# A change to a kernel

A Trainium2 kernel in raw Bass. Each change is traced through the code before it is run; then its result is given, and at the end why.

## The inputs

From the reference program:

~~~python
D_MODEL = 1024
BATCH = 1
SEQ = 256
DEPTH = 1
DEC_BATCH = 8
DEC_SEQ = 16
PAST_LEN = 256
CHUNK = 64
Q_BLOCK = 128
N_MEM = 256
H_MLA = 8
Q_LORA = 256
KV_LORA = 128
NOPE_DIM = 64
ROPE_DIM = 32
V_DIM = 64
ROPE_THETA = 10000.0
MLA_SCALE = (NOPE_DIM + ROPE_DIM) ** -0.5
H_FOX = 8
HD_FOX = 64
FOX_SCALE = HD_FOX ** -0.5
FORGET_BIAS_INIT = 3.0
H_MEM = 4
HD_MEM = 128
MEM_SCALE = HD_MEM ** -0.5
N_BRANCH = 3
N_EXPERTS = 64
TOP_K = 8
N_GROUPS = 8
TOPK_GROUPS = 4
D_EXPERT = 256
D_SHARED = 256
ROUTED_SCALE = 2.5
ALPHA = (2 * DEPTH) ** 0.25
BETA = (8 * DEPTH) ** -0.25
NORM_EPS = 1e-5
NEG_INF = -1e30
IN_WIDTHS = (Q_LORA, KV_LORA, ROPE_DIM, H_FOX * HD_FOX, H_FOX * HD_FOX, H_FOX * HD_FOX, H_FOX,
             H_MEM * HD_MEM, N_BRANCH * D_MODEL)
D_IN = sum(IN_WIDTHS)
kernel_name = "hybrid_mla_fox_memory_moe_stream_step"
~~~

The reference program's inputs, by name, type and shape:

~~~text
x_prompt: float32 [1, 256, 1024]
x_sample: float32 [8, 16, 1024]
mem_prompt: float32 [1, 256, 1024]
cache_mla_latent: float32 [1, 8, 256, 128]
cache_mla_krope: float32 [1, 8, 256, 32]
cache_fox_k: float32 [1, 8, 256, 8, 64]
cache_fox_v: float32 [1, 8, 256, 8, 64]
cache_fox_logf: float32 [1, 8, 256, 8]
cache_mem_k: float32 [1, 8, 256, 4, 128]
cache_mem_v: float32 [1, 8, 256, 4, 128]
ln1_g: float32 [1, 1024]
ln1_b: float32 [1, 1024]
w_in: float32 [1, 1024, 5544]
b_f: float32 [1, 8]
q_norm_g: float32 [1, 256]
w_q_up: float32 [1, 256, 768]
kv_norm_g: float32 [1, 128]
w_kv_up: float32 [1, 128, 1024]
w_mem_k: float32 [1, 1024, 512]
w_mem_v: float32 [1, 1024, 512]
w_br_mla: float32 [1, 512, 1024]
w_br_fox: float32 [1, 512, 1024]
w_br_mem: float32 [1, 512, 1024]
w_out: float32 [1, 1024, 1024]
ln2_g: float32 [1, 1024]
ln2_b: float32 [1, 1024]
w_router: float32 [1, 1024, 64]
router_bias: float32 [1, 64]
w_e_gate: float32 [1, 64, 1024, 256]
w_e_up: float32 [1, 64, 1024, 256]
w_e_down: float32 [1, 64, 256, 1024]
w_s_gate: float32 [1, 1024, 256]
w_s_up: float32 [1, 1024, 256]
w_s_down: float32 [1, 256, 1024]
~~~

## The kernel

This version passes the check below. Parts that the changes do not touch are left out, as marked.

~~~python
from contextlib import ExitStack
import numpy as np
import concourse.bass as bass
from concourse import mybir
F32 = mybir.dt.float32
I32 = mybir.dt.int32
ALU = mybir.AluOpType
ACT = mybir.ActivationFunctionType
AX = mybir.AxisListType.X
P = 128
D = 1024
KD = D // P
SEQ, NB, NQ, PAST, NMEM = 256, 8, 16, 256, 256
TT = 3
T = TT * P
H, HM = 8, 4
QL, KVL, RD, ND = 256, 128, 32, 64
CHUNK = 64
E, TOPK, NG, TG = 64, 8, 8, 4
FE = 256
CAP = 64
PAIRS = E // 2
CHUNK_CAP = 32
MORE = 92
FIXED = PAIRS + 1
LAST = PAIRS + MORE // 4
EARLY = PAIRS // 2 - 2
COLS = E + MORE + 16
ALPHA = 2.0 ** 0.25
EPS = 1e-5
NEG = -1e30
MLA_SCALE = float(96 ** -0.5)
FOX_SCALE = 0.125
MEM_SCALE = float(128 ** -0.5)
OFF = {}
# ... lines 36 to 39 left out
CST = {}
_c = 0
for _n, _w in (("ident", 128), ("tri", 128), ("ones", 256), ("blk", 128), ("strict", 128), ("causal", 128),
               ("wfox", 240), ("stack", 64), ("rope", 96), ("iota", MORE), ("tok", 3),
               ("oh", 8), ("eps", 1), ("unused", 1), ("chunks", 10), ("before", 64)):
    CST[_n] = (_c, _w)
    _c += _w
NCST = _c
NMASK = T + H * 256 + NB * P
MR = RD + 8
def constants():
# ... lines 51 to 61 left out
    def put(name, a):
        o, w = CST[name]
        c[:a.shape[0], o:o + w] = a
# ... lines 65 to 87 left out
    put("oh", oh)
    put("eps", np.full((P, 1), EPS))
    put("unused", 4096 + s)
    put("chunks", np.broadcast_to(CAP + CHUNK_CAP * np.arange(10), (P, 10)))
# ... lines 92 to 109 left out
    def both(name, col, n):
        w.append((name, 0, col, n))
        w.append((name, 4, col, n))
# ... lines 113 to 127 left out
def plan():
    U = units()
# ... lines 130 to 157 left out
    def load_keys(n):
        k, g, b = U[n][:3]
        if g != "s":
            return
        if k == "mla":
            s.append(("T", "clat", b))
        elif k == "fox":
            s.append(("T", "cfk", b, 0))
            s.append(("T", "cfk", b, 1))
        else:
            s.append(("T", "cmk", b, 0))
            s.append(("T", "cmk", b, 1))
    pieces = [(n, k) for n in range(6 * TT) for k in range(0, KD, 2)]
    def gate_piece():
        n, k = pieces.pop(0)
        s.append(("P", "g", n) if k == KD - 2 else ("gpiece", n, k))
# ... lines 174 to 206 left out
    for j in range(TT):
# ... lines 208 to 213 left out
        s.append(("ln1stats", j))
    s += [("T", "x1", 1, 0), ("T", "x1", 1, 1), ("ln1apply", TT - 1), ("V", "rt", 0), ("shpiece", 0)]
    s += [("T", "x1", TT - 1, 0), ("T", "x1", TT - 1, 1), ("V", "rt", 1), ("V", "router")]
    s += [("P", "sh", 0), ("shpiece", 1), ("P", "sh", 1), ("route",), ("V", "pos"), ("shpiece", 2), ("P", "sh", 2)]
    s += [("tables",), ("slots", 0), ("shpiece", 3), ("slots", 1), ("P", "sh", 3), ("shact",)]
# ... lines 219 to 224 left out
def build(nc, a, outs):
    U = units()
    PLAN = plan()
    WU = w_units()
    NW = 4
# ... lines 230 to 235 left out
    def done_at(*st):
        return pos_in[st] + 1
# ... lines 238 to 251 left out
    PROJ_STORES = 12
    first_of = {"lat": 0, "fk": 2, "fv": 4, "fq": 6, "mq": 8, "mk": 10, "mv": 12, "g": 14, "br": 26, "out": 32, "s_gate": 36, "s_up": 37, "s_down": 38}
    with ExitStack() as ctx:
        def region(name, cols):
            return ctx.enter_context(nc.sbuf_tensor(name, [P, cols], F32))
        def sem(name):
            return ctx.enter_context(nc.semaphore(name))
        class Space:
            def __init__(self, reg, cols, at=0):
                self.reg, self.cols, self.at = reg, cols, at
            def take(self, *shape):
                n = int(np.prod(shape))
                v = self.reg[:, self.at:self.at + n]
                self.at += n
                assert self.at <= self.cols, (self.at, self.cols)
                if len(shape) == 2:
                    v = v.rearrange("p (a b) -> p a b", b=shape[1])
                if len(shape) == 3:
                    v = v.rearrange("p (a b c) -> p a b c", b=shape[1], c=shape[2])
                return v
        cst = region("cst", NCST)
        lngb_cols, o_cols, y_cols, w_cols, a_cols, m_cols = 2048, 4608, 3072, NW * 2048, 24576, 2660
        lngb = region("lngb", lngb_cols)
        x_sb = region("x_sb", 3072)[:, :].rearrange("p (j d) -> p j d", j=TT)
        xT = region("xT", 3072)[:, :].rearrange("p (k t) -> p k t", k=KD)
        R_O = region("branch_out", o_cols)
        R_Y = region("merge", y_cols)
        R_W = region("weight_ring", w_cols)
        R_A = region("arena", a_cols)
        R_M = region("small", m_cols)
        idx = ctx.enter_context(nc.sbuf_tensor("idx", [P, 8], I32))
        table = ctx.enter_context(nc.sbuf_tensor("table", [1, 96], I32))
        def cc(name, rows=P):
            o, w = CST[name]
            return cst[0:rows, o:o + w]
# ... lines 287 to 290 left out
        A = Space(R_A, a_cols)
# ... lines 292 to 310 left out
        OE = Space(R_O, o_cols)
        mem_sb = OE.take(2, D)
        memT = OE.take(KD, 256)
        YE = Space(R_Y, y_cols)
# ... lines 315 to 320 left out
        B = Space(R_A, a_cols, late)
# ... lines 322 to 327 left out
        L = Space(lngb, lngb_cols)
# ... lines 329 to 334 left out
        Y = Space(R_Y, y_cols)
# ... lines 336 to 339 left out
        M = Space(R_M, m_cols)
# ... lines 341 to 345 left out
        ssq = M.take(6)
        rst = M.take(6)
        lft = M.take(4, 24)
        rt = M.take(3, 128)
        mark_fr = M.at
        FR = M.take(T)
        FX = M.take(256)
        LH = [M.take(256), Y.take(256)]
# ... lines 354 to 363 left out
        G = Space(R_M, m_cols, mark_fr)
# ... lines 365 to 367 left out
        N = Space(R_Y, y_cols)
# ... lines 369 to 373 left out
        TGP = R_W[:, 6144:6144 + TT * COLS * 3].rearrange("p (j x) -> p j x", j=TT)
# ... lines 375 to 386 left out
        XO = Space(R_O, o_cols)
# ... lines 388 to 397 left out
        SH = Space(R_O, o_cols, after_onehot)
# ... lines 399 to 406 left out
        gates_dram = nc.dram_tensor("gates", (6 * TT, P, 512), F32, kind="Internal").ap()
        x1_dram = nc.dram_tensor("x1_rows", (T, D), F32, kind="Internal").ap()
        ps = {r: [ctx.enter_context(nc.psum_tensor(f"ps_{r}{i}", [P, 512], F32)) for i in range(2)] for r in "PSTV"}
# ... lines 410 to 421 left out
        ln_loaded = sem("ln_loaded")
        stored = sem("stored")
        dve_step = sem("dve_step")
# ... lines 425 to 437 left out
        norm_ready = sem("norm_ready")
        lnv_ready = sem("lnv_ready")
        rstd1_ready = sem("rstd1_ready")
        x1_ready = sem("x1_ready")
        y_out = sem("y_out")
# ... lines 443 to 495 left out
        def rowblocks(m, k0, nk, c0, n):
            return m[k0 * P:(k0 + nk) * P, c0:c0 + n].rearrange("(k p) n -> p k n", p=P)
        def unit_stage(n):
            return U[n][4], U[n][5] // P
        def if_more(eng):
            eng.wait_ge(flag_ready, 1)
            n = eng.value_load(table[0:1, MORE:MORE + 1], min_val=0, max_val=MORE)
            return eng.If(n > 4)
        def strips(q, quad):
            return [(h * CHUNK_CAP, CHUNK_CAP, h) for h in range(4)] if quad else [(h * CAP, CAP, 2 * q + h) for h in range(2)]
        tiles = [ps["V"][0], ps["V"][1], ps["S"][1]]
# ... lines 507 to 523 left out
        def _(sp):
# ... lines 525 to 554 left out
            xs = [a["x_prompt"][0, 0:P], a["x_prompt"][0, P:2 * P], a["x_sample"].rearrange("b s d -> (b s) d")]
            sp.dma_start(x_sb[:, 0, :], xs[0]).then_inc(x_loaded[0], 16)
            sp.dma_start(ident, a["consts"][:, 0:P]).then_inc(ident_loaded, 16)
            w_load(sp, 0)
            w_load(sp, 1)
            for j in range(1, TT):
                sp.dma_start(x_sb[:, j, :], xs[j]).then_inc(x_loaded[j], 16)
            sp.dma_start(cst[:, P:NCST], a["consts"][:, P:NCST]).then_inc(cst_loaded, 16)
            w_load(sp, 2)
# ... lines 564 to 578 left out
            def wait_unit(kind, b, ring):
                n = next(i for i, u in enumerate(U) if u[:3] == (kind, "s", b))
                sp.wait_ge(done[ring], done_at("V", "o", n))
# ... lines 582 to 603 left out
            for n in range(first_of["br"], len(WU)):
# ... lines 605 to 607 left out
                if n == 29:
                    sp.wait_ge(done["V"], done_at("V", "b", 0, 0, 0))
                    sp.dma_start(lngb[:, 0:D], a["ln1_g"].to_broadcast([P, D])).then_inc(ln_loaded, 16)
                    sp.dma_start(lngb[:, D:2 * D], a["ln1_b"].to_broadcast([P, D])).then_inc(ln_loaded, 16)
            sp.wait_ge(free["T"], done_at("T", "y", 2, 1))
            sp.wait_ge(done["T"], done_at("T", "y", 2, 1))
            sp.dma_start(w_rt, rowblocks(a["w_router"][0], 0, KD, 0, E)).then_inc(router_loaded, 16)
            sp.dma_start(rb_b, a["router_bias"].to_broadcast([P, E])).then_inc(router_loaded, 16)
            sp.wait_ge(x1_ready, TT)
            sp.dma_start(x1_dram.rearrange("(j p) d -> p j d", p=P), x_sb).then_inc(x1_stored, 16)
            sp.dma_start(lngb[:, 0:D], a["ln2_g"].to_broadcast([P, D])).then_inc(ln2_loaded, 16)
            sp.dma_start(lngb[:, D:2 * D], a["ln2_b"].to_broadcast([P, D])).then_inc(ln2_loaded, 16)
            sp.wait_ge(done["P"], done_at("P", "sh", 3))
            sp.dma_start(tokens, a["consts"][:, NCST:NCST + T]).then_inc(tokens_loaded, 16)
# ... lines 622 to 630 left out
            for j in range(TT):
                sp.wait_ge(out_ready, j + 1)
                sp.dma_start(ys[j], x_sb[:, j, :]).then_inc(y_out, 16)
            sp.wait_ge(y_out, 16 * TT)
        def store_pair(eng, name, src):
            eng.dma_start(flat_out("p_" + name, 2), src[:, 0:2, :]).then_inc(stored, 16)
            eng.dma_start(flat_out("s_" + name, 1), src[:, 2:3, :]).then_inc(stored, 16)
        def flat_out(name, nj):
            o = outs[name]
            nd = len(o.shape)
            if nd == 4:
                return o.rearrange("o b s c -> (o b s) c").rearrange("(j p) c -> p j c", p=P)
            return o.rearrange("o b s h c -> (o b s) (h c)").rearrange("(j p) c -> p j c", p=P)
        @block.gpsimd
        def _(pool):
            pool.wait_ge(lat_ready, 1)
            store_pair(pool, "mla_latent", latn)
            store_pair(pool, "mla_krope", kr_rot)
            pool.wait_ge(logf_ready, 1)
            store_pair(pool, "fox_logf", lf_new)
            pool.wait_ge(free["P"], done_at("P", "fk", 2))
            store_pair(pool, "fox_k", fk_tok)
            pool.wait_ge(free["P"], done_at("P", "fv", 2))
            store_pair(pool, "fox_v", fv_tok)
            pool.wait_ge(free["P"], done_at("P", "mk", 1))
            pool.dma_start(flat_out("p_mem_k", 2), mk_tok).then_inc(stored, 16)
            pool.wait_ge(free["P"], done_at("P", "mv", 1))
            pool.dma_start(flat_out("p_mem_v", 2), mv_tok).then_inc(stored, 16)
            pool.wait_ge(stored, 16 * PROJ_STORES)
            pool.wait_ge(done["V"], done_at("V", "out", TT - 1, 1))
            nc.gpsimd.memset(TGP, 0.0).then_inc(tgp_cleared, 1)
            pool.wait_ge(tgp_cleared, 1)
            nc.gpsimd.memset(tgp[:, :, :, 2], -1.0).then_inc(tgp_cleared, 1)
            nc.gpsimd.memset(xg[0], 0.0).then_inc(xg_cleared, 1)
            nc.gpsimd.memset(back[1], 0.0).then_inc(back_ready, 1)
            pool.wait_ge(x1_stored, 16)
            pool.wait_ge(xg_cleared, 1)
            def gather(n, q):
                pool.wait_ge(idx_ready, n + 1)
                if not isinstance(n, int) or n >= 2:
                    pool.wait_ge(xg_turned, 2 * n - 2)
                pool.sem_inc(gathers_started, 1)
                pool.indirect_dma_start(xg[q], None, x1_dram, bass.IndirectOffsetOnAxis(ap=idx[:, q:q + 1], axis=0),
                                        bounds_check=T - 1, oob_is_err=False).then_inc(xg_loaded[q], 16)
            gather(0, 0)
            pool.wait_ge(done["P"], done_at("P", "sh", 3))
            nc.gpsimd.memset(yo[1], 0.0).then_inc(yo_ready, 2)
            nc.gpsimd.memset(xg[1], 0.0).then_inc(xg_cleared, 1)
            pool.wait_ge(xg_cleared, 2)
            gather(1, 1)
            gather(2, 0)
            with pool.Fori(0, EARLY) as i:
                for q in range(2):
                    gather(i * 2 + q + 3, 1 - q)
            for n in range(2 * EARLY + 3, FIXED):
                gather(n, n % 2)
            pool.wait_ge(xg_loaded[0], 16 * (FIXED // 2 + 1))
            pool.wait_ge(xg_loaded[1], 16 * (FIXED // 2))
            with if_more(pool):
                for n in range(FIXED, FIXED + 3):
                    gather(n, n % 2)
                with pool.Fori(0, (LAST - FIXED) // 2) as i:
                    for p in range(2):
                        gather(i * 2 + p + FIXED + 3, p)
                pool.wait_ge(xg_loaded[0], 16 * (LAST // 2 + 2))
                pool.wait_ge(xg_loaded[1], 16 * (LAST // 2 + 2))
        @block.tensor
        def _(pe):
            mm = nc.tensor.matmul
            def bank(st):
                n = pos_in[st]
                if n >= 2:
                    pe.wait_ge(free[st[0]], n - 1)
                return ps[st[0]][n % 2]
            def w_wait(n):
                s = n % NW
                per = [32 if WU[m][0] == "lat" else 16 for m in range(n + 1) if m % NW == s]
                pe.wait_ge(w_loaded[s], sum(per))
                return wring[:, s]
            def tr(out, in_, n):
                return nc.tensor.transpose(out, in_, ident[0:n, 0:n])
            def tok_major(st, first, src, j, w):
                out = bank(st)
                for k in range(KD):
                    if k % 4 == 0:
                        slot = w_wait(first + k // 4)
                    last = mm(out[:, 0:w], src[:, k, j * P:(j + 1) * P], slot[:, k % 4, 0:w], start=(k == 0), stop=(k == KD - 1))
                last.then_inc(done["P"], 1)
            def feat_major(st, first, m):
                out = bank(st)
                for k in range(KD):
                    if k % 4 == 0:
                        slot = w_wait(first + k // 4)
                    last = mm(out[:, 0:T], slot[:, k % 4, m * P:(m + 1) * P], xT[:, k, :], start=(k == 0), stop=(k == KD - 1))
                last.then_inc(done["P"], 1)
# ... lines 726 to 794 left out
            def gate_products(n, k0):
                st = ("P", "g", n)
                out = bank(st) if k0 == 0 else ps["P"][pos_in[st] % 2]
                slot = w_wait(first_of["g"] + (n // TT) * 2 + k0 // 4)
                j = n % TT
                for k in (k0, k0 + 1):
                    last = mm(out[:, :], xT[:, k, j * P:(j + 1) * P], slot[:, k % 4, :], start=(k == 0), stop=(k == KD - 1))
                if k0 == KD - 2:
                    last.then_inc(done["P"], 1)
            def slot_tokens(n, par, quad=False):
                w = 12 if quad else 6
                pe.wait_ge(onehot_built, n + 1)
                for j in range(TT):
                    last = mm(ps["S"][0][:, 0:w], onehot[par][:, j].rearrange("p h c -> p (h c)"), pcol[par][:, j, 0:w],
                              start=(j == 0), stop=(j == TT - 1))
                last.then_inc(slots_done, 1)
# ... lines 811 to 839 left out
            for st in PLAN:
                ring, key = st[0], st[1:]
                if ring == "T":
                    if key[0] == "x":
# ... lines 844 to 846 left out
                        for k in range(4):
                            kk = half * 4 + k
                            last = tr(out[:, k * P:(k + 1) * P], x_sb[:, j, kk * P:(kk + 1) * P], P)
                    elif key[0] == "mem":
                        _, j, half = key
# ... lines 852 to 921 left out
                    elif key[0] == "x1":
# ... lines 923 to 925 left out
                        for k in range(4):
                            kk = half * 4 + k
                            last = tr(out[:, k * P:(k + 1) * P], x_sb[:, j, kk * P:(kk + 1) * P], P)
                    last.then_inc(done["T"], 1)
                elif ring == "P":
# ... lines 931 to 980 left out
                elif ring == "V":
# ... lines 982 to 1018 left out
                    elif key[0] == "out":
# ... lines 1020 to 1026 left out
                        last.then_inc(done["V"], 1)
                    elif key[0] == "rt":
                        ts = slice(256, T) if key[1] else slice(0, 256)
                        pe.wait_ge(free["T"], done_at("T", "x1", 1 + key[1], 1))
# ... lines 1031 to 1036 left out
                    elif key[0] == "router":
                        out = bank(st)
                        for j in range(TT):
                            pe.wait_ge(free["V"], done_at("V", "rt", j // 2))
                            last = mm(out[:, j * E:(j + 1) * E], rT[:, j * P:(j + 1) * P], cc("stack"), start=True, stop=True)
                        last.then_inc(done["V"], 1)
# ... lines 1043 to 1059 left out
            def turn(n, q, count):
                pe.wait_ge(xg_loaded[q], 16 * count)
                if not isinstance(n, int):
                    pe.wait_ge(xgT_ready, 2 * n)
                xv = xg[q].rearrange("c (d k) -> c k d", k=KD)
                for half in range(2):
                    for k in range(4):
                        last = nc.tensor.transpose(ps["T"][half][:, k * P:(k + 1) * P], xv[:, half * 4 + k, :], ident)
                    last.then_inc(xg_turned, 1)
            def step(n, q, loaded, quad=False, turned=None, listed=False, lists=None):
                pe.wait_ge(xgT_ready, 2 * n + 2)
                for sems, w, bank, finished in ((gate_loaded, ew_gate, ps["P"][0], gate_done), (up_loaded2, ew_up, ps["P"][1], up_done)):
                    for c, at in loaded:
                        pe.wait_ge(sems[c], at)
                    for k in range(KD):
                        for r, wide, h in strips(q, quad):
                            last = mm(bank[r:r + wide, 0:256], xgT[q][:, k, r:r + wide], w[h][:, k, :], start=(k == 0), stop=(k == KD - 1))
                    last.then_inc(finished, 1)
                if turned is not None:
                    turn(n + 1, 1 - q, turned)
                pe.wait_ge(hid_ready, n + 1)
                pe.wait_ge(idx_ready, n + 3 if lists is None else lists)
                for m in range(2):
                    last = nc.tensor.transpose(ps["S"][0][:, m * P:(m + 1) * P], hid.rearrange("c (f m) -> c m f", m=2)[:, m, :], ident)
                last.then_inc(hid_turned, 1)
                pe.wait_ge(yo_ready, 2 * n + 2)
                pe.wait_ge(back_ready, n + 1)
                for k in range(6):
                    if k >= 2:
                        pe.wait_ge(added, 6 * n + 4 + k)
                    mm(tiles[k % 3][:, :], back[1 - q][:, (k // 2) * P:(k // 2 + 1) * P], yo[1 - q][:, (k % 2) * 512:(k % 2 + 1) * 512],
                       start=True, stop=True).then_inc(summed, 1)
                pe.wait_ge(hidT_ready, n + 1)
                if listed:
                    slot_tokens(n + 3, 1 - q, quad or (isinstance(n, int) and n + 3 >= PAIRS))
                for c, at in loaded:
                    pe.wait_ge(down_loaded[c], at)
                for half in range(2):
                    pe.wait_ge(added, 6 * n + 10 + half)
                    for m in range(2):
                        for r, wide, h in strips(q, quad):
                            last = mm(ps["V"][half][r:r + wide, :], hidT[:, m, r:r + wide],
                                      ew_down[h][:, m, half * 512:(half + 1) * 512], start=(m == 0), stop=(m == 1))
                    last.then_inc(down_done, 1)
            pe.wait_ge(free["T"], count["T"])
            turn(0, 0, 1)
            pe.wait_ge(idx_ready, 2)
            slot_tokens(2, 0)
            pe.wait_ge(free["P"], count["P"])
            pe.wait_ge(free["V"], count["V"])
            with pe.Fori(0, EARLY) as i:
                for q in range(2):
                    step(i * 2 + q, q, [(q, 32 * (i + 1))], turned=i + 1 + q, listed=True)
            for n in range(2 * EARLY, PAIRS):
                step(n, n % 2, [(n % 2, 32 * (n // 2 + 1))], turned=(n + 1) // 2 + 1, listed=n + 3 < FIXED, lists=min(n + 3, FIXED))
            step(PAIRS, 0, [(0, 32 * (PAIRS // 2 + 1)), (1, 32 * (PAIRS // 2 + 1))], quad=True, lists=FIXED)
            with if_more(pe):
                for n in range(FIXED, FIXED + 2):
                    slot_tokens(n, n % 2, True)
                turn(FIXED, FIXED % 2, FIXED // 2 + 1)
                slot_tokens(FIXED + 2, FIXED % 2, True)
                with pe.Fori(0, (LAST - FIXED) // 2) as i:
                    for p in range(2):
                        at = 32 * (PAIRS // 2 + 2) + (i * 2 + p) * 32
                        step(i * 2 + p + FIXED, 1 - p, [(0, at), (1, at)], quad=True, turned=i + (FIXED + 1) // 2 + 1, listed=True)
            pe.wait_ge(pairs_over, 2)
            for k in range(6):
                if k >= 3:
                    pe.wait_ge(last_added, k - 2)
                mm(tiles[k % 3][:, :], back[0][:, (k // 2) * P:(k // 2 + 1) * P], yo[0][:, (k % 2) * 512:(k % 2 + 1) * 512],
                   start=True, stop=True).then_inc(last_summed, 1)
        @block.scalar
        def _(act):
            chain = [0]
            def link(ins):
                chain[0] += 1
                ins.then_inc(act_step, 1)
                act.wait_ge(act_step, chain[0])
            gates = {"made": 0, "stored": 0}
            def store_gates():
                n = gates["stored"]
                if n < gates["made"]:
                    act.wait_ge(gate_ready, n + 1)
                    act.dma_start(gates_dram[n], estage).then_inc(gates_stored, 16)
                    gates["stored"] += 1
            fn = nc.scalar.activation
            act.wait_ge(cst_loaded, 16)
            one = cc("ones")[:, 0:1]
            eps = cc("eps")
            for st in PLAN:
                ring, key = st[0], st[1:]
                if ring == "P":
                    act.wait_ge(done["P"], done_at(*st))
                    src = ps["P"][pos_in[st] % 2]
                    if key[0] == "lat":
                        last = fn(lat_raw[:, key[1], :], src[:, 0:424], ACT.Copy)
                    elif key[0] == "fk":
                        last = fn(fk_tok[:, key[1], :], src[:, :], ACT.Copy)
                    elif key[0] == "fv":
                        last = fn(fv_tok[:, key[1], :], src[:, :], ACT.Copy)
                    elif key[0] == "fq":
                        last = fn(fqT[:, key[1], :], src[:, 0:T], ACT.Copy, scale=FOX_SCALE)
                    elif key[0] == "mq":
                        last = fn(mqT[:, key[1], :], src[:, 0:T], ACT.Copy, scale=MEM_SCALE)
                    elif key[0] == "mk":
                        last = fn(mk_tok[:, key[1], :], src[:, :], ACT.Copy)
                    elif key[0] == "mv":
                        last = fn(mv_tok[:, key[1], :], src[:, :], ACT.Copy)
                    elif key[0] == "qr":
                        last = fn(qr_tok[:, key[1], :], src[:, 0:256], ACT.Copy, scale=MLA_SCALE)
                    elif key[0] == "qn":
                        h = key[1]
                        if h >= 2:
                            act.wait_ge(done["P"], done_at("P", "qa", h - 2))
                        last = fn(qn_up[0:64, h % 2, :], src[0:64, 0:T], ACT.Copy)
                    elif key[0] == "qa":
                        h = key[1]
                        fn(qabsP[:, h, :], src[:, 0:256], ACT.Copy, scale=MLA_SCALE)
                        last = fn(qabsS.rearrange("p b (h q) -> p b h q", h=H)[:, :, h, :],
                                  src[:, 256:T].rearrange("p (b q) -> p b q", b=NB), ACT.Copy, scale=MLA_SCALE)
                    elif key[0] == "g":
                        n = key[1]
                        if n:
                            store_gates()
                            act.wait_ge(gates_stored, 16 * n)
                        last = fn(estage, src[:, :], ACT.Exp, scale=-1.0)
                        gates["made"] += 1
                    elif key[0] == "sh":
                        m = key[1]
                        if m < 2:
                            last = fn(sh_sil[:, m, :], src[:, 0:T], ACT.Silu)
                        else:
                            last = fn(sh_up[:, m - 2, :], src[:, 0:T], ACT.Copy)
                    last.then_inc(free["P"], 1)
                    if key[0] == "g":
                        c = key[1] // TT
                        if key[1] % TT == TT - 1 and c + 2 < 6:
                            w_load(act, first_of["g"] + 2 * (c + 2))
                            w_load(act, first_of["g"] + 2 * (c + 2) + 1)
                elif ring == "V" and key[0] == "b":
                    n = (key[1] * 2 + key[2]) * TT + key[3]
                    if n == 0:
                        store_gates()
                        act.wait_ge(gates_stored, 16 * 6 * TT)
                        act.wait_ge(free["V"], done_at("V", "o", len(U) - 1))
                        for m in range(2):
                            act.dma_start(egate[m], gates_dram[m]).then_inc(gates_loaded[m], 16)
                    if n + 2 < 6 * TT:
                        act.wait_ge(free["V"], done_at(*st))
                        act.dma_start(egate[n % 2], gates_dram[n + 2]).then_inc(gates_loaded[n % 2], 16)
                elif ring == "rms":
                    act.wait_ge(sq_ready, 1)
                    link(fn(rst[:, 0:3], ssq[:, 0:3], ACT.Ln, bias=eps, scale=1.0 / QL))
                    link(fn(rst[:, 3:6], ssq[:, 3:6], ACT.Ln, bias=eps, scale=1.0 / KVL))
                    fn(rst[:, :], rst[:, :], ACT.Exp, scale=-0.5).then_inc(rstd_ready, 1)
                    act.wait_ge(nz_ready, 1)
                    link(fn(lft[:, 2, :], lft[:, 1, :], ACT.Exp))
                    fn(lft[:, 3, :], lft[:, 2, :], ACT.Ln, bias=one).then_inc(lse_ready, 1)
                elif ring == "S":
                    n = key[0]
                    rows, nk = unit_stage(n)
                    act.wait_ge(max_ready, n + 1)
                    if n >= 3:
                        act.wait_ge(done["T"], done_at("T", "p", n - 3))
                    fn(prob[n % 3][0:rows, 0:nk * P], ps["S"][n % 2][0:rows, 0:nk * P], ACT.Exp, bias=mx[0:rows, n:n + 1],
                       accum_out=sm[0:rows, n:n + 1]).then_inc(exp_ready, 1)
                    store_gates()
                elif ring == "ln1stats":
                    j = key[0]
                    act.wait_ge(lnv_ready, j + 1)
                    link(fn(rst[:, j:j + 1], rt[:, 0, 2 * j + 1:2 * j + 2], ACT.Ln, bias=eps))
                    fn(rst[:, j:j + 1], rst[:, j:j + 1], ACT.Exp, scale=-0.5).then_inc(rstd1_ready, 1)
                elif st == ("V", "router"):
                    act.wait_ge(z_ready, 1)
                    fn(sel, sc, ACT.Exp, scale=-1.0).then_inc(ez_ready, 1)
            def pair(n, q):
                act.wait_ge(gate_done, n + 1)
                fn(sil, ps["P"][0][:, 0:256], ACT.Silu).then_inc(silu_ready, 1)
                act.wait_ge(back_ready, n + 2)
                for half in range(2):
                    act.wait_ge(down_done, 2 * n + half + 1)
                    fn(yo[q][:, half * 512:(half + 1) * 512], ps["V"][half][:, :], ACT.Copy, scale=now_info[:, q, 1:2])\
                        .then_inc(yo_ready, 1)
            with act.Fori(0, EARLY) as i:
                for q in range(2):
                    pair(i * 2 + q, q)
            for n in range(2 * EARLY, FIXED):
                pair(n, n % 2)
            act.wait_ge(yo_ready, 2 * FIXED + 2)
            with if_more(act):
                with act.Fori(0, (LAST - FIXED) // 2) as i:
                    for p in range(2):
                        pair(i * 2 + p + FIXED, 1 - p)
                act.wait_ge(yo_ready, 2 * LAST + 2)
            act.sem_inc(pairs_over, 1)
            for j in range(TT):
                act.wait_ge(lnv_ready, TT + j + 1)
                link(fn(rst[:, j:j + 1], rt[:, 0, 2 * j + 1:2 * j + 2], ACT.Ln, bias=eps))
                fn(rst[:, j:j + 1], rst[:, j:j + 1], ACT.Exp, scale=-0.5).then_inc(rstd1_ready, 1)
        @block.vector
        def _(dve):
            V = nc.vector
            steps = {dve_step: 0, more_step: 0}
            now = [dve_step]
            def link(ins):
                steps[now[0]] += 1
                ins.then_inc(now[0], 1)
                dve.wait_ge(now[0], steps[now[0]])
            dve.wait_ge(cst_loaded, 16)
            def rope(out, src, cos, sin, t):
                a1, a2 = src[..., 0:16], src[..., 16:32]
                link(V.tensor_tensor(t[0], a1, cos, ALU.mult))
                link(V.tensor_tensor(t[1], a2, sin, ALU.mult))
                link(V.tensor_tensor(out[..., 0:16], t[0], t[1], ALU.subtract))
                link(V.tensor_tensor(t[0], a1, sin, ALU.mult))
                link(V.tensor_tensor(t[1], a2, cos, ALU.mult))
                link(V.tensor_tensor(out[..., 16:32], t[0], t[1], ALU.add))
            def prep(n):
                kind, g, i, q, rows, keys = U[n]
                if n == 0:
                    link(V.memset(qbd_fox, 0.0))
                    link(V.memset(qbd_mem, 0.0))
                if n >= 3:
                    dve.wait_ge(done["S"], n - 2)
                if kind == "fox" and (g == "s" or q == 0):
                    dve.wait_ge(free["V"], done_at("V", "c", g))
                if kind == "fox" and g == "p" and q == 0:
                    link(V.tensor_scalar(LH[i % 2], FX, cc("oh")[:, i:i + 1], None, ALU.mult))
                if g == "s" and kind == "fox":
                    ts = slice(256 + NQ * i, 256 + NQ * (i + 1))
                    fx = FX[:, NQ * i:NQ * (i + 1)].unsqueeze(1).to_broadcast([P, H, NQ])
                    oh = cc("stack")[:, H * i:H * (i + 1)].unsqueeze(2).to_broadcast([P, H, NQ])
                    link(V.tensor_tensor(LH[0][:, 0:P].rearrange("p (h q) -> p h q", h=H), fx, oh, ALU.mult))
                    for half in range(2):
                        r = slice(half * 64, half * 64 + 64)
                        link(V.tensor_copy(qbd_fox[r, :, half * NQ:(half + 1) * NQ], fqT[r, :, ts]))
                if g == "s" and kind == "mem":
                    ts = slice(256 + NQ * i, 256 + NQ * (i + 1))
                    link(V.tensor_copy(qbd_mem[:, :, 0:NQ], mqT[:, :, ts]))
                dve.sem_inc(prep_ready, 1)
            def norm_stats(j):
                st6 = rt[:, 1, 16 * j:16 * j + 12]
                link(V.bn_stats(st6[:, 0:6], x_sb[:, j, 0:512]))
                link(V.bn_stats(st6[:, 6:12], x_sb[:, j, 512:D]))
                V.bn_aggr(rt[:, 0, 2 * j:2 * j + 2], st6).then_inc(lnv_ready, 1)
            def norm_apply(j, base, ready):
                dve.wait_ge(rstd1_ready, base + j + 1)
                xv = x_sb[:, j, :]
                link(V.scalar_tensor_tensor(xv, xv, rt[:, 0, 2 * j:2 * j + 1], lngb[:, 0:D], ALU.subtract, ALU.mult))
                V.scalar_tensor_tensor(xv, xv, rst[:, j:j + 1], lngb[:, D:2 * D], ALU.mult, ALU.add).then_inc(ready, 1)
            def route():
                dve.wait_ge(tgp_cleared, 2)
                dve.wait_ge(ez_ready, 1)
                link(V.tensor_scalar(sel, sel, 1.0, None, ALU.add))
                link(V.reciprocal(sc, sel))
                link(V.tensor_tensor(sel, sc, rb_b.unsqueeze(1).to_broadcast([P, TT, E]), ALU.add))
                for j in range(TT):
                    for g in range(NG):
                        ins = V.max(g8[:, j * NG + g, :], sel[:, j, g * 8:(g + 1) * 8])
                link(ins)
                link(V.tensor_tensor(gs, g8[:, :, 0], g8[:, :, 1], ALU.add))
                gk = [gs[:, j * 8:(j + 1) * 8].unsqueeze(1).to_broadcast([P, 8, 8]) for j in range(TT)]
                gi = [gs[:, j * 8:(j + 1) * 8].unsqueeze(2).to_broadcast([P, 8, 8]) for j in range(TT)]
                more = [masked[:, j, :].rearrange("p (i k) -> p i k", i=8) for j in range(TT)]
                same = [rep[:, j, :].rearrange("p (i k) -> p i k", i=8) for j in range(TT)]
                for j in range(TT):
                    V.tensor_tensor(more[j], gk[j], gi[j], ALU.is_gt)
                    ins = V.tensor_tensor(same[j], gk[j], gi[j], ALU.is_equal)
                link(ins)
                link(V.tensor_tensor(rep, rep, cc("before").unsqueeze(1).to_broadcast([P, TT, E]), ALU.mult))
                link(V.tensor_tensor(masked, masked, rep, ALU.add))
                for j in range(TT):
                    ins = V.tensor_reduce(gm[:, j * 8:(j + 1) * 8], more[j], AX, ALU.add)
                link(ins)
                link(V.tensor_scalar(gm, gm, float(TG), None, ALU.is_lt))
                keep = [gm[:, j * 8:(j + 1) * 8].unsqueeze(2).to_broadcast([P, 8, 8]) for j in range(TT)]
                grouped = [masked[:, j, :].rearrange("p (g c) -> p g c", g=8) for j in range(TT)]
                for j in range(TT):
                    ins = V.tensor_tensor(grouped[j], sel[:, j, :].rearrange("p (g c) -> p g c", g=8), keep[j], ALU.mult)
                link(ins)
                link(V.tensor_scalar(gm, gm, 1.0, 1e30, ALU.subtract, ALU.mult))
                for j in range(TT):
                    ins = V.tensor_tensor(grouped[j], grouped[j], keep[j], ALU.add)
                link(ins)
                for j in range(TT):
                    ins = V.max(t8[:, j, :], masked[:, j, :])
                link(ins)
                for j in range(TT):
                    ins = V.match_replace(rep[:, j, :], t8[:, j, :], masked[:, j, :], -3e38)
                link(ins)
                V.tensor_tensor(mask, rep, masked, ALU.not_equal).then_inc(mask_ready, 1)
                dve.wait_ge(mask_ready, 1)
                link(V.tensor_tensor(rep, sc, mask, ALU.mult))
                link(V.tensor_reduce(wsum, rep, AX, ALU.add))
                link(V.reciprocal(wsum, wsum))
                for j in range(TT):
                    V.tensor_scalar(tgp[:, j, 0:E, 1], rep[:, j, :], wsum[:, j:j + 1], 2.5, ALU.mult, ALU.mult)
                    ins = V.tensor_scalar(tgp[:, j, 0:E, 0], mask[:, j, :], 0.0, cc("tok")[:, j:j + 1], ALU.mult, ALU.add)
                link(ins)
                link(V.tensor_scalar(tgp[:, :, 0:E, 0], tgp[:, :, 0:E, 0], 1.0, None, ALU.add))
            def tables():
                dve.wait_ge(free["V"], done_at("V", "pos"))
                link(V.tensor_scalar(tgp[:, :, 0:E, 2], rep, -1.0, None, ALU.add))
            def more_chunks(k):
                dve.wait_ge(chunks_done, k + 1)
                if k == 0:
                    link(V.tensor_copy(counts[0:E], ps["S"][1][0:E, 0:1]))
                    link(V.tensor_scalar(over[0:E], cc("chunks", E), counts[0:E], None, ALU.is_lt))
                    V.tensor_reduce(chunks[0:E], over[0:E], AX, ALU.add).then_inc(chunks_ready, 1)
                elif k == 1:
                    link(V.tensor_copy(first[0:E], ps["S"][1][0:E, 0:1]))
                    link(V.tensor_scalar(since[0:E], cc("iota", E), first[0:E], None, ALU.subtract))
                    link(V.tensor_scalar(begun[0:E], since[0:E], 0.0, None, ALU.is_ge))
                    link(V.scalar_tensor_tensor(is_in[0:E], since[0:E], chunks[0:E], begun[0:E], ALU.is_lt, ALU.mult))
                    link(V.tensor_scalar(shift[0:E], since[0:E], float(CHUNK_CAP), float(CAP) - 4096.0, ALU.mult, ALU.add))
                    V.tensor_tensor(shift[0:E], shift[0:E], is_in[0:E], ALU.mult).then_inc(begun_ready, 1)
                else:
                    V.tensor_copy(table[0:1, 0:MORE + 1], ps["S"][1][0:1, P:P + MORE + 1]).then_inc(flag_ready, 1)
                    link(V.tensor_scalar(offs, ps["S"][1][:, 0:MORE], 4096.0, None, ALU.add))
            def more_columns(lo, hi):
                dve.wait_ge(flag_ready, 1)
                for i in range(lo, hi):
                    e = dve.value_load(table[0:1, i:i + 1], min_val=0, max_val=E - 1)
                    ins = V.tensor_copy(tgp[:, :, E + i:E + i + 1, :].rearrange("p j o c -> p j (o c)"),
                                        tgp[:, :, bass.ds(e, 1), :].rearrange("p j o c -> p j (o c)"))
                link(ins)
                at = tgp[:, :, E + lo:E + hi, 2]
                link(V.tensor_tensor(at, at, offs[:, lo:hi].unsqueeze(1).to_broadcast([P, TT, hi - lo]), ALU.subtract))
            def build_onehot(n, par, quad=False):
                strips_n, wide = (4, CHUNK_CAP) if quad else (2, CAP)
                first_col = E + (n - PAIRS) * 4 if quad else 2 * n
                V.tensor_copy(pcol[par][:, :, 0:3 * strips_n], tgp[:, :, bass.ds(first_col, strips_n), :].rearrange("p j h c -> p j (h c)"))\
                    .then_inc(column_copied, 1)
                dve.wait_ge(column_copied, n + 1)
                iota = cc("iota")[:, 0:wide].unsqueeze(1).to_broadcast([P, strips_n, wide])
                for j in range(TT):
                    pos = pcol[par][:, j, 0:3 * strips_n].rearrange("p (h c) -> p h c", c=3)[:, :, 2:3].to_broadcast([P, strips_n, wide])
                    oh = onehot[par][:, j].rearrange("p h c -> p (h c)").rearrange("p (h c) -> p h c", c=wide)
                    ins = V.tensor_tensor(oh, iota, pos, ALU.is_equal)
                ins.then_inc(onehot_built, 1)
            def copy_slots(n, par, quad=False, kept=False):
                dve.wait_ge(slots_done, n + 1)
                out = ps["S"][0]
                V.tensor_scalar(empty, out[:, 0:1], 0.0, cc("unused"), ALU.is_equal, ALU.mult).then_inc(empty_found, 1)
                for h, (r, wide, _) in enumerate(strips(0, quad)):
                    V.tensor_copy(fresh[r:r + wide, 1:2], out[r:r + wide, 3 * h + 1:3 * h + 2])
                dve.wait_ge(empty_found, n + 1)
                V.scalar_tensor_tensor(fresh[:, 0:1], out[:, 0:1], -1.0, empty, ALU.add, ALU.add).then_inc(info_ready, 1)
                dve.wait_ge(info_ready, n + 1)
                V.tensor_copy(idx[:, par:par + 1], fresh[:, 0:1]).then_inc(idx_ready, 1)
                ins = V.tensor_copy(info[:, bass.ds(n, 1), :].rearrange("p o c -> p (o c)"), fresh)
                if kept:
                    link(ins)
            for st in PLAN:
                ring, key = st[0], st[1:]
                if ring == "T":
                    dve.wait_ge(done["T"], done_at(*st))
                    src = ps["T"][pos_in[st] % 2]
                    src4 = src[:, :].rearrange("p (k t) -> p k t", k=4)
                    if key[0] in ("x", "mem", "y", "x1"):
                        dst = {"x": xT, "mem": memT, "y": yT, "x1": xT}[key[0]]
                        _, j, half = key
                        last = V.tensor_copy(dst[:, half * 4:half * 4 + 4, j * P:(j + 1) * P], src4)
                    elif key[0] == "uk":
                        last = V.tensor_copy(wukT[0:64, key[1] * 4:key[1] * 4 + 4, :], src4[0:64])
                    elif key[0] == "lat":
                        ts = slice(key[1] * P, (key[1] + 1) * P)
                        V.tensor_copy(qnT[:, :, ts], src4[:, 0:2, :])
                        V.tensor_copy(latT[:, ts], src4[:, 2, :])
                        last = V.tensor_copy(krT[0:RD, ts], src4[0:RD, 3, :])
                    elif key[0] == "qr":
                        _, j, half = key
                        if j < 2:
                            last = V.tensor_copy(qrP[0:RD, half * 4:half * 4 + 4, j * P:(j + 1) * P], src4[0:RD])
                        else:
                            last = V.tensor_copy(
                                qrS[0:RD].rearrange("p b (h q) -> p h b q", h=H)[:, half * 4:half * 4 + 4],
                                src[0:RD, :].rearrange("p (h b q) -> p h b q", h=4, b=NB))
                    elif key[0] == "fk":
                        last = V.tensor_copy(fkT[:, :, key[1] * P:(key[1] + 1) * P], src4)
                    elif key[0] == "mk":
                        last = V.tensor_copy(mkT[:, :, key[1] * P:(key[1] + 1) * P], src4)
                    elif key[0] == "clat":
                        b = key[1]
                        n = next(i for i, u in enumerate(U) if u[:3] == ("mla", "s", b))
                        dve.wait_ge(done["S"], n - 2)
                        V.tensor_copy(latTc.rearrange("p (t c) -> p t c", t=2), src4[:, 0:2, :])
                        last = V.tensor_copy(krTc[0:RD].rearrange("p (t c) -> p t c", t=2), src4[0:RD, 2:4, :])
                    elif key[0] in ("cfk", "cmk"):
                        _, b, t = key
                        kd = "fox" if key[0] == "cfk" else "mem"
                        n = next(i for i, u in enumerate(U) if u[:3] == (kd, "s", b))
                        dve.wait_ge(done["S"], n - 2)
                        dst = fkTc if key[0] == "cfk" else mkTc
                        last = V.tensor_copy(dst[:, :, t * P:(t + 1) * P], src4)
                    elif key[0] == "o":
                        kind, g, i, q, rows, keys = U[key[1]]
                        sv = src[:, 0:P].rearrange("p (m c) -> p m c", m=4)
                        ts = slice(256 + NQ * i, 256 + NQ * (i + 1))
                        if kind == "fox":
                            V.tensor_copy(oT[0:64, 1, :, ts], sv[0:64, :, 0:NQ])
                            last = V.tensor_copy(oT[64:P, 1, :, ts], sv[64:P, :, NQ:2 * NQ])
                        else:
                            last = V.tensor_copy(oT[:, 2, :, ts], sv[:, :, 0:NQ])
                    elif key[0] == "p":
                        n = key[1]
                        rows, nk = unit_stage(n)
                        if n >= 2:
                            dve.wait_ge(done["V"], done_at("V", "o", n - 2))
                        if rows == P:
# ... lines 1470 to 1474 left out
                elif ring == "P" and key[0] == "g":
                    dve.wait_ge(free["P"], done_at(*st))
                    e = estage
                    link(V.tensor_scalar(e, e, 1.0, None, ALU.add))
                    V.reciprocal(e, e).then_inc(gate_ready, 1)
                elif ring == "rms":
                    dve.wait_ge(free["P"], done_at("P", "lat", 2))
# ... lines 1482 to 1494 left out
                    cosk, sink = rope_t[:, :, 0:16], rope_t[:, :, 16:32]
                    tmp = [rt[:, i, 0:48].rearrange("p (j c) -> p j c", j=TT) for i in range(2)]
                    rope(kr_rot, lat_raw[:, :, 384:416], cosk, sink, tmp)
                    dve.wait_ge(rstd_ready, 1)
                    for j in range(TT):
                        V.scalar_tensor_tensor(qn[:, j, :], lat_raw[:, j, 0:QL], rst[:, j:j + 1], gq_b, ALU.mult, ALU.mult)
                        ins = V.scalar_tensor_tensor(latn[:, j, :], lat_raw[:, j, QL:QL + KVL], rst[:, 3 + j:4 + j], gkv_b,
                                                     ALU.mult, ALU.mult)
                    ins.then_inc(lat_ready, 1)
# ... lines 1504 to 1506 left out
                    lf_flat = lf_new.rearrange("p j h -> p (j h)")
                    link(V.tensor_tensor(lf_flat, lft[:, 0, :], lft[:, 3, :], ALU.subtract))
                    V.tensor_scalar(LFn[:, :, 0:8], lf_new, -1.0, None, ALU.mult)
                    V.tensor_copy(LFn[:, :, 32:40], lf_new).then_inc(logf_ready, 1)
                elif ring == "qrope":
# ... lines 1512 to 1514 left out
                    s = rope_t[:, j, 16:32].unsqueeze(1).to_broadcast([P, H, 16])
                    tmp = [rt[:, i, 0:128].rearrange("p (h c) -> p h c", h=H) for i in range(2)]
                    rope(qr_rot[:, j, :].rearrange("p (h c) -> p h c", h=H), qr_tok[:, j, :].rearrange("p (h c) -> p h c", h=H),
                         c, s, tmp)
# ... lines 1519 to 1534 left out
                    V.tensor_reduce(mx[0:rows, n:n + 1], ps["S"][n % 2][0:rows, 0:nk * P], AX, ALU.max, negate=True)\
                        .then_inc(max_ready, 1)
                elif ring == "norm":
# ... lines 1538 to 1540 left out
                    dve.sem_inc(free["S"], 1)
                    if U[n][1] == "s" and U[n][0] != "mla":
                        V.reciprocal(rs[0:rows, n:n + 1], sm[0:rows, n:n + 1]).then_inc(norm_ready, 1)
                        continue
                    link(V.reciprocal(rs[0:rows, n:n + 1], sm[0:rows, n:n + 1]))
                    pv = prob[n % 3][0:rows, 0:nk * P]
                    V.tensor_scalar(pv, pv, rs[0:rows, n:n + 1], None, ALU.mult).then_inc(norm_ready, 1)
                elif ring == "V":
# ... lines 1549 to 1603 left out
                    elif key[0] == "out":
                        _, j, half = key
                        cs = slice(half * 512, (half + 1) * 512)
                        last = V.scalar_tensor_tensor(x_sb[:, j, cs], x_sb[:, j, cs], ALPHA, src[:, :], ALU.mult, ALU.add)
                    elif key[0] == "rt":
                        ts = slice(256, T) if key[1] else slice(0, 256)
                        last = V.tensor_copy(rT[:, ts], src[:, ts])
# ... lines 1611 to 1619 left out
                    elif key[0] == "shd":
                        _, j, half = key
                        dve.wait_ge(x1_stored, 16)
                        cs = slice(half * 512, (half + 1) * 512)
                        last = V.scalar_tensor_tensor(x_sb[:, j, cs], x_sb[:, j, cs], ALPHA, src[:, :], ALU.mult, ALU.add)
                    last.then_inc(free["V"], 1)
                    if key == ("router",):
# ... lines 1627 to 1650 left out
            def take_turned(n, par):
                for half in range(2):
                    dve.wait_ge(xg_turned, 2 * n + half + 1)
                    V.tensor_copy(xgT[par][:, half * 4:half * 4 + 4, :], ps["T"][half][:, :].rearrange("p (k c) -> p k c", k=4)).then_inc(xgT_ready, 1)
# ... lines 1655 to 1661 left out
                V.tensor_copy(hidT.rearrange("p m c -> p (m c)"), ps["S"][0][:, 0:256]).then_inc(hidT_ready, 1)
# ... lines 1663 to 1674 left out
            def add_tile(k):
                xv = x_sb[:, k // 2, (k % 2) * 512:(k % 2 + 1) * 512]
                return V.tensor_tensor(xv, xv, tiles[k % 3][:, :], ALU.add)
            dve.sem_inc(added, 6)
            dve.wait_ge(tokens_loaded, 16)
# ... lines 1680 to 1717 left out
_INS = ["x_prompt", "x_sample", "mem_prompt", "cache_mla_latent", "cache_mla_krope", "cache_fox_k", "cache_fox_v",
# ... lines 1719 to 1721 left out
_OUTS = [("y_prompt", (1, 256, 1024)), ("y_sample", (8, 16, 1024)), ("p_mla_latent", (1, 1, 256, 128)),
# ... lines 1723 to 1726 left out
def kernel(**inputs):
# ... lines 1728 to 1731 left out
    for name in _INS:
        v = np.ascontiguousarray(inputs[name])
        arrays[name] = v
        a[name] = nc.dram_tensor(name, v.shape, F32, kind="ExternalInput").ap()
    arrays["consts"] = constants()
    a["consts"] = nc.dram_tensor("consts", (P, NCST + T + NMASK), F32, kind="ExternalInput").ap()
    outs = {n: nc.dram_tensor(n, s, F32, kind="ExternalOutput").ap() for n, s in _OUTS}
# ... lines 1739 to 1742 left out
~~~

## The check

Each version is built for the chip and then run in the instruction-level simulator with its race detector on. The run must end, and the outputs must be finite and agree with the reference within bounds. A version can fail by a data race, a semaphore race, a deadlock, NaN or inf, wrong values, a read of memory that it has not written, or a refusal by the build. The simulator fills memory that was never written with NaN and refuses most reads of bytes that still belong to an earlier tile.

## Change 1, to the kernel above

~~~diff
--- before.py
+++ after.py
@@ -1227,8 +1227,7 @@
                 elif ring == "ln1stats":
                     j = key[0]
                     act.wait_ge(lnv_ready, j + 1)
-                    link(fn(rst[:, j:j + 1], rt[:, 0, 2 * j + 1:2 * j + 2], ACT.Ln, bias=eps))
-                    fn(rst[:, j:j + 1], rst[:, j:j + 1], ACT.Exp, scale=-0.5).then_inc(rstd1_ready, 1)
+                    fn(rst[:, j:j + 1], rt[:, 0, 2 * j + 1:2 * j + 2], ACT.Sqrt, bias=eps).then_inc(rstd1_ready, 1)
                 elif st == ("V", "router"):
                     act.wait_ge(z_ready, 1)
                     fn(sel, sc, ACT.Exp, scale=-1.0).then_inc(ez_ready, 1)
@@ -1254,8 +1253,7 @@
             act.sem_inc(pairs_over, 1)
             for j in range(TT):
                 act.wait_ge(lnv_ready, TT + j + 1)
-                link(fn(rst[:, j:j + 1], rt[:, 0, 2 * j + 1:2 * j + 2], ACT.Ln, bias=eps))
-                fn(rst[:, j:j + 1], rst[:, j:j + 1], ACT.Exp, scale=-0.5).then_inc(rstd1_ready, 1)
+                fn(rst[:, j:j + 1], rt[:, 0, 2 * j + 1:2 * j + 2], ACT.Sqrt, bias=eps).then_inc(rstd1_ready, 1)
         @block.vector
         def _(dve):
             V = nc.vector
@@ -1303,9 +1301,10 @@
                 link(V.bn_stats(st6[:, 6:12], x_sb[:, j, 512:D]))
                 V.bn_aggr(rt[:, 0, 2 * j:2 * j + 2], st6).then_inc(lnv_ready, 1)
             def norm_apply(j, base, ready):
-                dve.wait_ge(rstd1_ready, base + j + 1)
                 xv = x_sb[:, j, :]
                 link(V.scalar_tensor_tensor(xv, xv, rt[:, 0, 2 * j:2 * j + 1], lngb[:, 0:D], ALU.subtract, ALU.mult))
+                dve.wait_ge(rstd1_ready, base + j + 1)
+                link(V.reciprocal(rst[:, j:j + 1], rst[:, j:j + 1]))
                 V.scalar_tensor_tensor(xv, xv, rst[:, j:j + 1], lngb[:, D:2 * D], ALU.mult, ALU.add).then_inc(ready, 1)
             def route():
                 dve.wait_ge(tgp_cleared, 2)
~~~

### Trace

1. The diff, hunk by hunk.
 - ACT, `ln1stats` branch: a linked Ln and then an Exp(-0.5) become one Sqrt into `rst[:, j]`, bias `eps`, incrementing `rstd1_ready`.
 - ACT tail, second norm: the same replacement, after `lnv_ready` TT+j+1.
 - DVE `norm_apply`: the wait on `rstd1_ready` moves below the first `scalar_tensor_tensor`, and a linked in-place reciprocal of `rst[:, j]` is added.
 No buffer, PSUM bank or shape changes.

2. ACT arithmetic. The old pair gave exp(-0.5·ln(var+eps)). The new pair gives sqrt(var+eps) on ACT and 1/that on DVE, the same quantity. The Trainium skill gives a measured Sqrt error of at most 58 ULP on [1,2), so the values should stay close. Both operands are SBUF fp32 `[P, 1]` columns, and `eps` is a column of `cst` covered by `cst_loaded`. The value under the root is positive, so no NaN arises.

3. ACT links. Two `link` calls go, each with its `act_step` increment and wait. `chain[0]` counts at trace time, so the remaining values stay consistent. Does the Sqrt need the link? It reads `rt[:, 0, 2j+1]`, ordered by `lnv_ready` >= j+1 (then TT+j+1). It writes `rst[:, j]`, which no later ACT instruction in that branch reads. Closed. `rstd1_ready` still takes one increment per j: 1, 2, 3, then 4, 5, 6.

4. Reciprocal. `dve.wait_ge(rstd1_ready, base + j + 1)` stands directly before it, so for j = 0 it waits 1 and for j = 2 it waits 3 (base 0). The Sqrt that made `rst[:, j]` has then completed. `link` waits for the reciprocal before the second `scalar_tensor_tensor` reads `rst[:, j:j+1]`. ACT writes other columns for other j. For the second norm, ACT rewrites column j only after the later `bn_aggr` signals, which follows the earlier reads in the DVE queue. `link` increments its counter at trace time, and `norm_apply` adds one more per call; the count and the wait move together. Closed.

5. The moved instruction. `link(V.scalar_tensor_tensor(xv, xv, rt[:, 0, 2 * j:2 * j + 1], lngb[:, 0:D], ...))` reads the mean. The writer is `V.bn_aggr(rt[:, 0, 2 * j:2 * j + 2], st6).then_inc(lnv_ready, 1)`, also on DVE, and it is not linked. Which wait ordered them before? ACT waited `lnv_ready` >= j+1 and then incremented `rstd1_ready`, and DVE waited for that before the read. The removed position therefore carried two dependencies: the rstd and the mean. Only the first is restored after the move.

6. Does another DVE wait stand between? Follow j = 2 in the plan. The loop ends with `s.append(("ln1stats", j))`, and then comes `("T", "x1", 1, 0), ("T", "x1", 1, 1), ("ln1apply", TT - 1)`. So DVE runs `bn_aggr` for j = 2, then two copies out of `ps["T"]`, then the subtract. Each copy waits `done["T"]`. Those transposes read row block 1 of `x_sb` and, through `bank`, wait for `free["T"]` of the position two earlier. For `x1,1,1` that is the second `T` stage before it, placed before `("T","x1",1,0)`'s copy is required; none of the printed waits needs `bn_aggr` for j = 2 to have finished. The copies increment `free["T"]` and are not linked. No printed line waits on `lnv_ready` on DVE.

7. Can in-order issue close it? The Trainium skill states that DRAIN does not make a same-engine read after a write safe, and names a `[P,1]` statistic used as the next op's per-partition scalar. It also says one intervening DVE op removed the staleness measured there, so the two copies may hide it on the chip. That is an observation about staleness, not a semaphore order. The kernel's printed code orders its DVE statistics by `link` or by a wait such as `column_copied` or `info_ready`, and the check runs a race detector.

8. Other j. For j = 0 and 1 the lines around `ln1apply` are left out (plan), so the distance there is unknown. A following `norm_stats` would cover the earlier aggregate through its links if it came first. The second norm's call order is left out as well. The handlers for `ln1stats` and `ln1apply` are not printed; a hidden wait there cannot be counted.

9. Weighing. Values, counts and operands close. The access left open is the mean column of `rt`: `bn_aggr` writes it and the moved subtract reads it with no semaphore between them, on every schedule for j = 2. The forecast is a reported data race on `rt`, before any value difference shows.

Verdict before the run: it fails with a data race (chance of passing: 11 in 100).

### Result

The version failed with a data race.

~~~text
RaceCondition: Single-core race (core 0)
READ(small) without proper synchronization with prior op WRITE(small) which is DVE instruction #616, but this READ is only synchronized with DVE instructions through #615.
Prior Instruction I-7750 : DVE BNStatsAggregate wait:S[dve_step]>=158 out=[dt.float32@small_set+740:[[2660, 128], [1, 2]]] in=[dt.float32@small_set+868:[[2660, 128], [1, 12]]]  update:S[lnv_ready]++1
Current Instruction I-7754 : DVE TensorScalarPtr wait:S[ln_loaded]>=32 out=[dt.float32@x_sb_set:[[3072, 128], [1, 1024]]] in=[dt.float32@x_sb_set:[[3072, 128], [1, 1024]], dt.float32@small_set+740:[[2660, 128], [1, 1]], dt.float32@lngb_set:[[2048, 128], [1, 1024]]] op0=AluOpType.subtract reverse0=False op1=AluOpType.mult reverse1=False apply_transpose=False is_tensor_scalar_addr=False is_scalar_tensor_tensor=True is_tensor_tensor_scan=False negate_second_output=False  update:S[dve_step]++1
~~~

## Trying a fix

Step 5 found it: `bn_aggr` (#616, I-7750) writes the mean at `small` column 740, and the moved subtract (I-7754) reads it, synchronized only through #615. Operand columns 740 and 868 differ by 128+14j, so j is 0. The same helper serves every j and both norms.

~~~diff
--- before.py
+++ after.py
@@ -1302,4 +1302,5 @@
                 V.bn_aggr(rt[:, 0, 2 * j:2 * j + 2], st6).then_inc(lnv_ready, 1)
             def norm_apply(j, base, ready):
+                dve.wait_ge(lnv_ready, base + j + 1)
                 xv = x_sb[:, j, :]
                 link(V.scalar_tensor_tensor(xv, xv, rt[:, 0, 2 * j:2 * j + 1], lngb[:, 0:D], ALU.subtract, ALU.mult))
~~~

The subtract now waits for the very increment that `bn_aggr` makes. `lnv_ready` takes one increment per row block, 1 to 3 and then 4 to 6, the same counts as `rstd1_ready`, so `base + j + 1` fits provided `norm_stats` precedes each apply, as ACT already needs. Sqrt and the linked reciprocal stay. The risks are an ordering in the left-out call sites and a routing near-tie moved by Sqrt rounding; both look small. Chance of passing: 88 in 100.

The patched version passed the check.

The patched version passed, so the added wait cures the fault, and the run showed no second one behind it (not run on a chip). The wait covers only the aggregate, so the subtract still stands ahead of the wait for the Sqrt and no part of the change is given up. That both norms call this helper, with a base of TT in the second, rests on left-out lines; the printed ACT tail, which waits for `lnv_ready` at TT+j+1, fits it.

## Why change 1 failed

The rule is in the Trainium skill's VectorE page: DRAIN does not make a same-engine read after a write safe. In the passing kernel the mean was ordered through ACT: `rstd1_ready` rises only after `act.wait_ge(lnv_ready, j + 1)`, and the subtract stood below DVE's wait on it. That page also found that one intervening DVE op removed the stale read. Whether one lies between this pair is not printed, so harm on a chip is possible but unsettled.

The trace in hindsight. Step 5 decided it: the moved wait carried the mean as well as the rstd. The reported pair is j = 0, while steps 6 and 9 argued j = 2; step 8 left j = 0 open. The failing run stopped at its first race, so it shows nothing of j = 2.
Step 8 goes wrong in "The handlers for `ln1stats` and `ln1apply` are not printed": ACT's `ln1stats` branch is printed, and the diff edits it; only the DVE handling is not shown.
Step 6's account of `bank` for the `x1` transposes, and so step 9's "on every schedule for j = 2", rest on left-out lines. The patched version's pass bears out steps 2 to 4 on the Sqrt and the reciprocal, for the simulator.

To carry over. When a wait is moved below an instruction, list every operand that the instruction reads or writes and check which of them the old wait ordered, also indirectly through another engine; on VectorE, queue order alone does not make a read of what an earlier instruction wrote safe.
